# Transformer layer with two attention kinds, gated output and embedding term

A Trainium2 kernel in Tile, and a series of changes to it. Each change is traced through the code, then its result is given.

The kernel keeps activations as feature-by-token tiles in two token halves and splits the fp32 operands of its dense products into an F32R high part and a remainder, so that three matmuls stand for one dense product. PE accumulates into PSUM tags "dn", "z", "t" and "o", ScalarE and VectorE evacuate and split, and DMA queues move weights in and spill intermediates to DRAM tiles. Generators in `urgent`, `jobs` and `beside` are advanced by `step()` between matmuls, which interleaves both attention kinds and the background sums with the dense products. The later gate and output products work on quarter blocks of the weights, with sums and differences of activation quarters held in reused `act` slots. Tracked reads and writes of each tile become semaphore waits, and each tag hands out its `bufs` slots in the order of first writes.

## The inputs

The reference program's inputs, by name, type and shape:

~~~text
x: float32 [1, 1024, 2048]
p: float32 [1, 1, 1024, 256]
g_pre: float32 [1, 2048]
w_in: float32 [1, 2048, 7184]
w_a2: float32 [1, 16, 512]
b_a: float32 [1, 512]
g_gla_head: float32 [1, 256]
w_out: float32 [1, 2048, 2048]
g_post: float32 [1, 2048]
w_ple_gate: float32 [1, 2048, 2048]
b_ple_gate: float32 [1, 2048]
w_ple_proj: float32 [1, 256, 2048]
~~~

## The kernel

This version passes the check below. Parts that the changes do not touch are left out, as marked.

~~~python
from collections import deque
import functools
import heapq
import itertools
import numpy as np
import concourse.bass as bass
from concourse import mybir
from concourse._compat import with_exitstack
F32 = mybir.dt.float32
F32R = mybir.dt.float32r
U8 = mybir.dt.uint8
U16 = mybir.dt.uint16
AF = mybir.ActivationFunctionType
ALU = mybir.AluOpType
P = 128
D = 2048
T = 1024
HT = 512
KT = D // P
HALVES = (0, 1)
GLA_HEADS = 4
SB_HEADS = 8
DK = 128
TAU = 16.0
EPS = 1e-6
PLE = 256
LEVELS = (64, 32, 16, 8, 4, 2, 1)
OFF_GQ, OFF_GK, OFF_GV, OFF_GG, OFF_LR = 0, 512, 1024, 2048, 3072
OFF_SQ, OFF_SK, OFF_SV, OFF_SG = 3088, 4112, 5136, 6160
def unit_offsets():
    offs = []
    for h in range(GLA_HEADS):
        offs += [OFF_GK + P * h, OFF_GQ + P * h, OFF_GV + 2 * P * h, OFF_GV + 2 * P * h + P]
    for h in range(SB_HEADS):
        offs += [OFF_SK + P * h, OFF_SQ + P * h, OFF_SV + P * h]
    return offs
RATE_GLA = 1.0
W0, W1, W2 = 3, 6, 1
RATE_SB = 0.9
W3 = 4
V_MID, V_END, VW = ("X", "X"), ("E", "E"), 3
L1, L2, PERIOD = 8, 8, 5
W = 2 * HT
KP = KT // 2
LAG = 10
RATE_BG = 0.5
RATE_TAIL = 1.1
LAST_11 = 4
PACE_QKV, PACE_TAIL = 15, 4
@with_exitstack
def layer(ctx, tc, xT, w_in, w_gate, w_lr, w_a2, b_a, g_pre, g_head, w_out, g_post,
          w_g, b_g, w_p, pT, ident, masks, sel_in, out):
    nc = tc.nc
    V, A, G, PE = nc.vector, nc.scalar, nc.gpsimd, nc.tensor
    dma = nc.sync.dma_start
    dma2 = nc.sync.dma_start
    const = ctx.enter_context(tc.tile_pool(name="const", bufs=1))
    def gap(pool, n):
        pool.tile([P, n // 4], F32, name=f"gap{len(gaps)}")
        gaps.append(n)
    gaps = []
    gap(const, 128)
    act = ctx.enter_context(tc.tile_pool(name="act", bufs=1))
    top = ctx.enter_context(tc.tile_pool(name="top", bufs=1, side="right"))
    gap(top, 224)
    w_open = tc.tile_pool(name="w", bufs=4, side="right")
    wpool = w_open.__enter__()
    dram = ctx.enter_context(tc.tile_pool(name="dram", bufs=1, space=bass.MemoryType.DRAM))
    psum = ctx.enter_context(tc.tile_pool(name="psum", bufs=1, space=bass.MemoryType.PSUM))
    serial = [0]
    def nm(base):
        serial[0] += 1
        return f"{base}_{serial[0]}"
    def ps(tag):
        bufs = {"dn": 4, "z": 2, "t": 1, "o": 1}[tag]
        return psum.tile([P, HT], F32, tag=tag, name=nm(tag), bufs=bufs)
    def load_const(ap, dt=F32):
        t = const.tile(list(ap.shape), dt, name=nm("c"))
        dma(t, ap)
        return t
    def mm(o, lhsT, rhs, start, stop):
        PE.matmul(o, lhsT, rhs, start=start, stop=stop)
    def f(t):
        return t.bitcast(F32)
    A.preload_act_table_set("natural_log_exp_and_others")
    gpre_s = load_const(g_pre)
    gap(const, 192)
    ones_r = const.tile([P, P], F32R, name="ones_r")
    def split(hi, lo, src, eng=None):
        A.activation(hi, src, AF.Copy)
        (eng or V).tensor_tensor(lo, src, f(hi), op=ALU.subtract)
    def raw_tile():
        return wpool.tile([P, HT], F32, tag="raw", name=nm("raw"), bufs=2)
    new_raw = [raw_tile]
    turn_raw = [0]
    lo_eng = [V]
    def wload(src):
        n = src.shape[-1]
        with tc.high_priority(offset=700):
            raw = new_raw[turn_raw[0] % len(new_raw)]()
            turn_raw[0] += 1
            hi = wpool.tile([P, HT], F32R, tag="hi", name=nm("hi"))
            lo = wpool.tile([P, HT], F32R, tag="lo", name=nm("lo"))
            dma(raw[:, :n], src)
            split(hi[:, :n], lo[:, :n], raw[:, :n], lo_eng[turn_raw[0] % len(lo_eng)])
        return hi, lo
    def act_wide(hf, kp):
        return (act.tile([P, W], F32R, tag=f"h{hf}_{kp}", name=nm("ah")),
                act.tile([P, W], F32R, tag=f"l{hf}_{kp}", name=nm("al")))
    def part(t, k):
        return t[:, (k % 2) * HT:(k % 2 + 1) * HT]
    def parts(pairs):
        return [tuple(part(t, i) for t in pair) for pair in pairs for i in range(2)]
    def dense(wsrc, acts, halves, evac):
        out_ps = {hf: ps("dn") for hf in halves}
# ... lines 116 to 134 left out
    def advance(queue):
        while queue:
            if next(queue[0], None) is not None:
                return True
            queue.popleft()
        return False
    def step():
        advance(urgent)
        pace[0] += 1
        if pace[0] % pace[1] == 0:
            advance(beside)
        rate[0] += rate[1]
        while rate[0] >= 1.0:
            rate[0] -= 1.0
            advance(jobs)
    def column_sums(z, src, hi, lo):
        split(hi, lo, src)
        mm(z, ones_r, hi, True, False)
        mm(z, ones_r, lo, False, True)
    def rsqrt_mean(acc, n, dst, new):
        z = ps("z")
        column_sums(z, acc, new(F32R), new(F32R))
        a, y, t = new(), new(), new()
        V.tensor_scalar(a, z, 1.0 / n, EPS, op0=ALU.mult, op1=ALU.add)
        A.activation(y, a, AF.Ln)
        A.activation(y, y, AF.Exp, scale=-0.5)
        V.tensor_tensor(t, y, y, op=ALU.mult)
        V.tensor_tensor(t, t, a, op=ALU.mult)
        V.tensor_scalar(t, t, -0.5, 1.5, op0=ALU.mult, op1=ALU.add)
        V.tensor_tensor(dst, y, t, op=ALU.mult)
    def new_rstd(hf):
        return const.tile([P, HT], F32, tag=f"rstd{hf}", name=nm("rstd"))
    rstd = {}
    def U(n):
        return [w_in[n, q] for q in range(4)]
    x_act = {hf: [None] * KT for hf in HALVES}
    pair = {}
    acc = {}
    lr_ps = {0: ps("t"), 1: ps("o")}
    first = [{hf: ps("dn") for hf in HALVES} for _ in range(2)]
    with tc.tile_pool(name="start", bufs=1) as sp:
        ones = sp.tile([P, P], F32, name="ones")
        V.memset(ones, 1.0)
        V.tensor_copy(ones_r, ones)
        warm = ps("z")
        for _ in range(14):
            mm(warm[:, :P], ones, ones, True, True)
        lr_raw = sp.tile([P, KT, 16], F32, name="lr_raw")
        lr_w = sp.tile([P, KT, 32], F32, name="lr_w")
        dma(lr_raw, w_lr)
        G.memset(lr_w, 0.0)
        V.tensor_tensor(lr_w[:, :, :16], lr_raw,
                        gpre_s.rearrange("p (k o) -> p k o", o=1).to_broadcast([P, KT, 16]), op=ALU.mult)
        raws = {hf: [] for hf in HALVES}
        squares_left = deque()
        def square(hf, k, raw):
            if k == 0:
                acc[hf] = new_rstd(hf)
                A.activation(acc[hf], raw, AF.Square)
                return
            sq = sp.tile([P, HT], F32, tag=f"sq{hf}", name=nm("sq"), bufs=2)
            A.activation(sq, raw, AF.Square)
            (V if hf == 0 else G).tensor_tensor(acc[hf], sq, acc[hf], op=ALU.add)
        for q in range(4):
            w = [wload(w_in[n, q]) for n in range(2)]
            for kk in range(4):
                k = 4 * q + kk
                sl = slice(kk * P, (kk + 1) * P)
                for hf in HALVES:
                    raw = sp.tile([P, HT], F32, tag="xraw", name=nm("xraw"), bufs=20)
                    dma(raw, part(xT[hf, k // 2], k))
                    raws[hf].append(raw)
                    if k % 2 == 0:
                        pair[hf] = act_wide(hf, k // 2)
                    ah, al = (part(t, k) for t in pair[hf])
                    x_act[hf][k] = (ah, al)
                    A.activation(ah, raw, AF.Copy, scale=gpre_s[:, k:k + 1])
                    V.scalar_tensor_tensor(al, raw, gpre_s[:, k:k + 1], f(ah), op0=ALU.mult,
                                           op1=ALU.subtract)
                    squares_left.append((hf, k, raw))
                    if len(squares_left) > LAG:
                        square(*squares_left.popleft())
                    for n in range(2):
                        mm(first[n][hf], w[n][0][:, sl], ah, k == 0, False)
                        mm(first[n][hf], w[n][1][:, sl], ah, False, False)
                        mm(first[n][hf], w[n][0][:, sl], al, False, k == KT - 1)
                    if kk == 3:
                        for g in range(4):
                            PE.matmul(lr_ps[hf][32 * g:32 * g + 32], lr_w[:, 4 * q + g], raws[hf][4 * q + g],
                                      start=q == 0, stop=q == 3, tile_position=(0, 32 * g))
        idn, gpost_s, bg_s, ba_s, ghead_s = (load_const(a) for a in (ident, g_post, b_g, b_a, g_head))
        gap(const, 64)
        while squares_left:
            square(*squares_left.popleft())
    o_d = [[dram.tile([P, W], F32, name=f"o_d{kp}_{hf}") for kp in range(KP)] for hf in HALVES]
    og_d = [[dram.tile([P, W], F32, name=f"og_d{n}_{hf}") for n in range(KP)] for hf in HALVES]
    keep = ctx.enter_context(tc.tile_pool(name="keep", bufs=1, reuse_waits="tile"))
    with tc.tile_pool(name="att", bufs=1, reuse_waits="tile") as ap:
        BUFS = {"u": 12, "E": 2, "X": 2, "s": 2, "q": 1, "v": 1, "b": 1, "st": 2, "o": 1, "eb": 4}
        GLA_BUFS = {"a2": 1, "a2h": 1, "a2c": 1, "lr": 1, "kt": 1, "o2": 1, "mask": 1}
        SB_BUFS = {"E2": 2, "s2": 2}
        own = [tc.tile_pool(name="gla", bufs=1, reuse_waits="tile")]
        own.append(own[0].__enter__())
        def to_sb():
            own[0].__exit__(None, None, None)
            own[0] = tc.tile_pool(name="sb", bufs=1, reuse_waits="tile")
            own[1] = own[0].__enter__()
        def at(tag, shape=(P, HT), dt=F32):
            pool, bufs = (ap, BUFS[tag]) if tag in BUFS else (own[1], {**GLA_BUFS, **SB_BUFS}[tag])
            return pool.tile(list(shape), dt, tag=tag, name=nm(tag), bufs=bufs)
        eb_gap = []
        lrT = at("lr", dt=F32R)
        mask_s = at("mask", (P, P + 640), U8)[:, :P + 512]
        sel = at("E")
        dma(sel[:, :P + 2], sel_in)
        sel_r = at("X", (P, P), F32R)
        V.tensor_copy(sel_r, sel[:, :P])
        pick = const.tile([P, 2], F32, name="pick")
# ... lines 253 to 258 left out
        def evac_plain(dst, scale=None):
            def go(hf, p):
                dst[hf] = at("u")
                if scale is None:
                    V.tensor_tensor(dst[hf], p, rstd[hf], op=ALU.mult)
                else:
                    V.scalar_tensor_tensor(dst[hf], p, scale, rstd[hf], op0=ALU.mult, op1=ALU.mult)
            return go
        def evac_turned(dst, parts):
            def go(hf, p):
                vt = at("v")
                V.tensor_tensor(vt, p, rstd[hf], op=ALU.mult)
                if parts == 1:
                    dst[hf] = at("u")
                else:
                    dst[hf] = (at("u", dt=F32R), at("u", dt=F32R))
                urgent.append(turn(vt, dst[hf], parts))
            return go
        def turn_by_dma(src, n, mid, tag):
            pl = at(mid, (P, 2 * n), U16)
            A.activation(pl.rearrange("p (two n) -> p two n", two=2),
                         src.bitcast(U16)[:, :2 * n].rearrange("p (n two) -> p two n", two=2), AF.Copy)
            tt = at(tag, (P, 2 * n), U16)
            nc.sync.dma_start(tt.rearrange("p (c t) -> p c t", t=P), pl, transpose=True)
            return tt.rearrange("p (two c t) -> p two c t", two=2, t=P)
        def turn(vt, dst, parts):
            w = turn_by_dma(vt, HT, V_MID[parts - 1], V_END[parts - 1])
            for _ in range(VW):
                yield 1
            full = dst if parts == 1 else at("o")
            V.tensor_copy(full.bitcast(U16).rearrange("p (c t two) -> p two c t", c=4, two=2), w)
            if parts == 2:
                split(*dst, full)
            yield 1
        def ch(t, c):
            return t[:, c * P:(c + 1) * P]
        def gla(h, kp, qp, vp):
# ... lines 296 to 302 left out
            S = None
            for hf in HALVES:
# ... lines 305 to 336 left out
                def cut(t, hl):
                    r = t.rearrange("p (n two h) -> p n two h", two=2, h=hl)
                    return r[:, :, 0, :], r[:, :, 1, :]
# ... lines 340 to 353 left out
                def upper(t, hl):
                    r = t.rearrange("p (c n two h) -> p c n two h", c=4, two=2, h=hl)
                    return r[:, :, :, 1, :]
                def mask(i, hl):
                    n = 64 // hl
                    m = mask_s[:, P + i * 64:P + (i + 1) * 64].rearrange("p (o n h) -> p o n h", o=1, h=hl)
                    return m.to_broadcast([P, 4, n, hl])
                def level(li, x):
                    hl = LEVELS[li]
                    z = ps("z")
                    n = P - hl
                    for c in range(4):
                        mm(z[:n, c * 64:(c + 1) * 64].rearrange("p (n h) -> p n h", h=hl), ch(x, c)[:, :n],
                           cut(ch(x, c), hl)[1], True, True)
                    V.copy_predicated(upper(sc[:n], hl), mask(li, hl)[:n],
                                      z[:n, :256].rearrange("p (c n h) -> p c n h", c=4, h=hl))
                def sums(src):
                    n = src.shape[-1]
                    hi, lo = at("X", dt=F32R), at("E", dt=F32R)
                    split(hi[:, :n], lo[:, :n], src)
                    return hi[:, :n], lo[:, :n]
                def add_up(hi, lo):
                    n = hi.shape[-1]
                    z = ps("z")
                    mm(z[:, :n], ones_r, hi, True, False)
                    mm(z[:, :n], ones_r, lo, False, True)
                    return z
                def prep_diag():
                    e = at("E")
                    V.tensor_tensor(e, k, q, op=ALU.mult)
                    return sums(e)
                def put_diag(x):
                    c4 = "p (c t) -> p c t"
                    V.copy_predicated(sc.rearrange(c4, c=4),
                                      mask_s[:, :P].rearrange(c4, c=1).to_broadcast([P, 4, P]),
                                      add_up(*x).rearrange(c4, c=4))
                def prep_one():
                    e = at("E", (P, 256))
                    b_lo, b_hi = (v[:, :, 0] for v in cut(b, 1))
                    V.tensor_tensor(e, b_hi, b_lo, op=ALU.subtract)
                    A.activation(e, e, AF.Exp, scale=1.0 / TAU)
                    V.tensor_tensor(e, e, cut(k, 1)[0][:, :, 0], op=ALU.mult)
                    V.tensor_tensor(e, e, cut(q, 1)[1][:, :, 0], op=ALU.mult)
                    return sums(e)
                def put_one(x):
                    z = add_up(*x)[:, :256].rearrange("p (c n h) -> p c n h", c=4, h=1)
                    V.copy_predicated(upper(sc, 1), mask(6, 1), z)
                def prep_two():
                    x_lo, x_hi = cut(factors(2), 2)
                    e = at("E")
                    e3 = e.rearrange("p (s n h) -> p s n h", s=2, h=2)
                    V.tensor_tensor(e3[:, 0], x_lo, x_hi, op=ALU.mult)
                    V.tensor_tensor(e3[:, 1], x_lo[:, :, ::-1], x_hi, op=ALU.mult)
                    return sums(e)
                def put_two(x):
                    z = add_up(*x).rearrange("p (s c n h) -> p s c n h", s=2, c=4, h=2)
                    V.copy_predicated(upper(sc, 2), mask(5, 2), z[:, 0])
                    V.copy_predicated(upper(sc, 2), mask(7, 2), z[:, 1])
# ... lines 412 to 431 left out
                for pr in range(2):
                    op = ps("o").rearrange("p (v t) -> p v t", v=2)
                    for c in (2 * pr, 2 * pr + 1):
# ... lines 435 to 439 left out
                        if not (hf == 1 and c == 3):
# ... lines 441 to 449 left out
                            S = S1
# ... lines 451 to 463 left out
                for dv in range(2):
                    V.scalar_tensor_tensor(ot[dv], ot[dv], ghead_s[:, dv:dv + 1], r,
                                           op0=ALU.mult, op1=ALU.mult)
                    dma2(part(o_d[hf][h], dv), ot[dv])
        def sb():
            scale = float(P) ** -0.5
            tick = [0]
            later = []
            def pause(n):
                for _ in range(n):
                    tick[0] += 1
                    while later and later[0][0] <= tick[0]:
                        heapq.heappop(later)[2]()
                    yield 1
            def at_tick(t, fn):
                heapq.heappush(later, (tick[0] + t, len(order), fn))
                order.append(0)
            order = []
            items = [(hf, pr, c0) for hf in HALVES for pr in range(2)
                     for c0 in range(HT * hf, -1, -HT)]
            for h in range(SB_HEADS):
                while h not in sb_ready or (h == 0 and urgent):
                    yield from pause(1)
                kp, qp, vp = sb_ready.pop(h)
                if h == 0:
                    to_sb()
                kh, kl, qs, carry, accum = {}, {}, {}, {}, {}
                for hf, tag in ((0, "b"), (1, "q")):
                    kh[hf] = at(tag, dt=F32R)
                    kl[hf] = at("u", dt=F32R)
                    split(kh[hf], kl[hf], kp[hf])
                    yield from pause(1)
                def query(hf, qi):
                    if (hf, qi) not in qs and qi < 4:
                        t = at("st", (P, 256), F32R)
                        split(t[:, :P], t[:, P:], ch(qp[hf], qi))
                        qs[hf, qi] = t
                    return qs.get((hf, qi))
                def scores(hf, qi, c0):
                    S = (4 * hf + qi + 1) * P
                    n = min(S, c0 + HT) - c0
# ... lines 505 to 510 left out
                    kq = at("X", (P, HT + 64))[:, :HT + 1]
                    tag = "E2" if qi % 2 else "E"
                    sg = at(tag)
                    A.activation(kq[:, :n], z[:, :n], AF.Sigmoid, scale=-scale)
                    A.activation(sg[:, :n], z[:, :n], AF.Sigmoid, scale=scale)
                    if c0 == HT * hf:
                        G.memset(kq[:, n:n + 1], 1.0)
                        for t, fill in ((kq, 1.0), (sg, 0.0)):
                            G.affine_select(out=t[:, n - P:n], in_=t[:, n - P:n],
                                            pattern=[[-1, P]], compare_op=ALU.is_gt,
                                            fill=fill, base=0, channel_multiplier=1)
                    else:
                        V.tensor_copy(kq[:, n:n + 1], carry[qi])
                    rev = kq[:, 0:n][:, ::-1]
# ... lines 525 to 543 left out
                def values(h, vp, accum, item, g, last, w):
# ... lines 545 to 548 left out
                    for i in range(2):
# ... lines 550 to 553 left out
                        wi = slice(256 * i, 256 * i + m)
                        begin = c0 == HT * hf and c == 0
                        mm(reg, vh, wh[:, wi], begin, False)
                        mm(reg, vl, wh[:, wi], False, False)
                        mm(reg, vh, wl[:, wi], False, last and i == 1)
                    if last and pr == 1:
                        ot = at("o")
                        o4 = ot.rearrange("p (a j t) -> p a j t", a=2, j=2)
                        a4 = op.rearrange("p (a j t) -> p a j t", a=2, j=2)
                        for j in range(2):
                            A.activation(o4[:, :, j], a4[:, :, 1 - j], AF.Copy)
                        dma2(part(o_d[hf][4 + h // 2], h), ot)
                for item in items:
                    hf, pr, c0 = item
                    rows = [scores(hf, 2 * pr, c0)]
                    yield from pause(1)
                    rows.insert(0, scores(hf, 2 * pr + 1, c0))
                    groups = rows[0][1] // 256
                    for g in range(groups):
                        w = []
                        at_tick(L1 + 2 * g, functools.partial(turned, w, g, rows))
                        at_tick(L1 + L2 + 2 * g, functools.partial(
                            values, h, vp, accum, item, g, c0 == 0 and g == groups - 1, w))
                    yield from pause(PERIOD)
            while later:
                yield from pause(1)
        sb_ready = {}
        def norm_first(hf):
            for _ in range(8 if hf == 0 else 1):
                yield 1
            tags = iter("ssEEv")
            rsqrt_mean(acc[hf], D, acc[hf], lambda dt=F32: at(next(tags), dt=dt))
            rstd[hf] = acc[hf]
            for i in range(2):
                t = heads[0][i][hf]
                V.tensor_tensor(t, t, rstd[hf], op=ALU.mult)
        def low_rank(hf):
            rows, rest = slice(64 * hf, 64 * hf + 64), slice(64 * hf + 32, 64 * hf + 64)
            t, hi, lo = at("v"), at("s", dt=F32R), at("s", dt=F32R)
            V.tensor_tensor(t, lr_ps[hf], rstd[hf], op=ALU.mult)
            split(hi, lo, t)
            for _ in range(W3):
                yield 1
# ... lines 597 to 601 left out
        sx_d = {n: [dram.tile([P, W], F32, name=f"{n}x_d{i}") for i in range(4)] for n in ("S1", "S2", "S3", "S4")}
        def x_sums():
            def x_part(hf, k):
                t = at("u")
                dma2(t, part(xT[hf, k // 2], k))
                return t
            def keep(name, k, t):
                dma2(part(sx_d[name][k // 2], k), t)
            for k in range(8):
                g, g8 = gpre_s[:, k:k + 1], gpre_s[:, k + 8:k + 9]
                s1, a21 = x_part(1, k + 8), x_part(1, k)
                A.activation(s1, s1, AF.Copy, scale=g8)
# ... lines 614 to 631 left out
        for u, (h, i) in enumerate(flat):
            dst = heads[h][i]
            if i == 1 and h < GLA_HEADS:
                ev = evac_plain(dst, float(DK) ** -0.5)
            elif i >= 2:
                ev = evac_turned(dst, 1 if h < GLA_HEADS else 2)
            else:
                ev = evac_plain(dst)
            if u == 5:
                beside.append(x_sums())
            if u < 2:
                for hf in HALVES:
                    with tc.high_priority(offset=1500):
                        dst[hf] = at("u")
                        A.activation(dst[hf], first[u][hf], AF.Copy, scale=1.0 if u == 0 else float(DK) ** -0.5)
                if u == 1:
                    urgent.extend(job(hf) for job in (norm_first, low_rank) for hf in HALVES)
            else:
                dense(U(u), x_act, HALVES, ev)
            if i == len(heads[h]) - 1:
                if h < GLA_HEADS:
                    jobs.append(gla(h, heads[h][0], heads[h][1], heads[h][2:]))
                else:
                    sb_ready[h - GLA_HEADS] = heads[h]
                    if h == GLA_HEADS:
                        jobs.append(sb())
                    rate[1] = RATE_SB if h > GLA_HEADS else rate[1]
        u1_d = dram.tile([P, W], F32, name="u1_d")
        c11_d = [dram.tile([P, W], F32, name=f"c11_d{i}") for i in range(4)]
        g_sets = {"S1": [], "S2": []}
        def x_set(name, hf):
            for k in range(8):
                t = at("u")
                dma2(t, part(sx_d[name][k // 2], k))
                yield 1
                if k % 2 == 0:
                    wides = act_wide(hf, k // 2)
                pair = tuple(part(x, k) for x in wides)
                split(*pair, t)
                g_sets[name].append(pair)
        def small_product(a, src, evac):
            p = ps("dn")
            for q in range(2):
                hi, lo = wload(part(src, q))
                for kk in range(4):
                    k = 4 * q + kk
                    sl = slice(kk * P, (kk + 1) * P)
                    ah, al = a[k]
                    mm(p, hi[:, sl], ah, k == 0, False)
                    mm(p, lo[:, sl], ah, False, False)
                    mm(p, hi[:, sl], al, False, k == 7)
                    if k % 2:
                        step()
            with tc.high_priority(offset=300):
                evac(p)
        u1_s = {}
        def keep_u1(j):
            def go(p):
                if j < 6:
                    if j % 2 == 0:
                        u1_s[j // 2] = keep.tile([P, W], F32, tag="ar", name=nm("ar"), bufs=3)
                    A.activation(part(u1_s[j // 2], j), p, AF.Copy)
                    return
                u1_s[j] = at("u")
                A.activation(u1_s[j], p, AF.Copy)
                dma2(part(u1_d, j), u1_s[j])
            return go
        def keep_11(j, new):
            def go(p):
                t = new()
                V.tensor_tensor(t, p, part(u1_s[j // 2], j) if j < 6 else u1_s[j], op=ALU.add)
                dma2(part(c11_d[j // 2], j), t)
            return go
        while beside:
            advance(beside)
        rate[1], pace[1] = RATE_TAIL, PACE_TAIL
        beside.append(x_set("S2", 1))
        for j in range(8):
            small_product(x_act[0][:8], w_gate[0, 0, j], keep_u1(j))
        while beside:
            advance(beside)
        beside.append(x_set("S1", 0))
        order_11 = (6, 7, 0, 1, 2, 3, 4, 5)
        for j in order_11[:8 - LAST_11]:
            small_product(x_act[0][8:], w_gate[1, 0, j], keep_11(j, lambda: at("u")))
        while urgent or jobs or beside:
            advance(beside)
            advance(urgent) or advance(jobs)
        own[0].__exit__(None, None, None)
    mp = ctx.enter_context(tc.tile_pool(name="mix", bufs=1, reuse_waits="tile"))
    late = [None]
    def mt(tag, bufs, n=W, dt=F32, name=None):
        pool = keep if tag == "ar" else mp if tag in ("wr", "wh", "wl", "cw") else late[0]
        return pool.tile([P, n], dt, tag=tag, name=nm(name or tag), bufs=bufs)
    cw = {}
    def at_cw(j):
        if j % 2 == 0:
            cw[0] = mt("cw", 1)
        return part(cw[0], j)
    for j in order_11[8 - LAST_11:]:
        small_product(x_act[0][8:], w_gate[1, 0, j], keep_11(j, lambda: at_cw(j)))
    w_open.__exit__(None, None, None)
    late[0] = ctx.enter_context(tc.tile_pool(name="late", bufs=1, reuse_waits="tile", side="right"))
    if True:
        slots = [[(1, kp) for kp in range(4, 8)], [(1, kp) for kp in range(4)], [(0, kp) for kp in range(4)]]
        def drams(name, n):
            return [dram.tile([P, W], F32, name=f"{name}{i}") for i in range(n)]
        def state(which):
            return [act.tile([P, W], F32, tag=f"{which}0_{kp}", name=nm("st")) for kp in range(4, 8)]
        def to_slot(s, i, raw):
            pair = act_wide(*slots[s][i])
            split(*pair, raw)
            return pair
        spare = itertools.cycle((("ar", 3), ("ar", 3), ("ar", 3), ("cw", 1)))
        def staged(src):
            t = mt(*next(spare))
            dma2(t, src)
            return t
        def job(gen):
            jobs.append(gen)
        def drain():
            while jobs:
                advance(jobs)
        def add(dst, a, b):
            V.tensor_tensor(dst, a, b, op=ALU.add)
        def sub(dst, a, b):
            V.tensor_tensor(dst, a, b, op=ALU.subtract)
        def wload2(src):
            raw = mt("wr", 4)
            dma(raw, src)
            return raw
        def wsplit(raw):
            hi, lo = mt("wh", 3, dt=F32R), mt("wl", 3, dt=F32R)
            split(hi, lo, raw)
            return hi, lo
        ahead = functools.partial(tc.high_priority, offset=700)
        soon = functools.partial(tc.high_priority, offset=300)
        def product(a, w, mid=None, at=4):
            p = ps("dn")
            hi, lo = w
            for k in range(8):
                sl = slice(k * P, (k + 1) * P)
                ah, al = a[k]
                mm(p, hi[:, sl], ah, k == 0, False)
                mm(p, lo[:, sl], ah, False, False)
                mm(p, hi[:, sl], al, False, k == 7)
                if mid and k == at:
                    mid()
                step()
            return p
        st_u, st_v = state("h"), state("l")
        def u(j):
            return part(st_u[j // 2], j)
        def v(j):
            return part(st_v[j // 2], j)
        sets = {}
        def fill(name, slot, make):
            pairs = []
            for i in range(4):
                raw = make(i)
                yield 1
                pairs.append(to_slot(slot, i, raw))
                yield 1
            sets[name], sets[name + " pairs"] = parts(pairs), pairs
        def plain(src):
            return lambda i: staged(src[i])
        def both(a, b, op):
            def make(i):
                x, y = staged(a[i]), staged(b[i])
                op(x, x, y)
                return x
            return make
# ... lines 804 to 823 left out
        def squares(hf, c):
            if hf not in squared:
                squared[hf] = mt("acc", 1)
                A.activation(squared[hf], c, AF.Square)
                return
            sq = mt("sq", 1)
            A.activation(sq, c, AF.Square)
            add(squared[hf], sq, squared[hf])
# ... lines 832 to 848 left out
        def stream(hf, kp, c):
            x = staged(xT[hf, kp])
            for n in (2 * kp, 2 * kp + 1):
                V.scalar_tensor_tensor(part(c, n), part(c, n), gpost_s[:, n:n + 1], r[hf],
                                       op0=ALU.mult, op1=ALU.mult)
            add(c, c, x)
            dma2(h_d[hf][kp], c)
            yield 1
        wide = {}
        def gate(n, hf, p, other):
            key = n // 8, hf
            if n % 2 == 0:
                wide[key] = mt("ev", 4)
            z = wide[key]
            with soon():
                add(part(z, n), p, other)
            if n % 2 == 0:
                return
            finish(z, hf, n // 2)
        def finish(z, hf, kp):
            o, g = staged(o_d[hf][kp]), mt("sq", 1)
            z3 = z.rearrange("p (a t) -> p a t", a=2)
            V.tensor_tensor(z3, z3, rstd[hf].rearrange("p (o t) -> p o t", o=1).to_broadcast([P, 2, HT]),
                            op=ALU.mult)
            A.activation(g, z, AF.Silu)
            V.tensor_tensor(z, g, o, op=ALU.mult)
            dma2(og_d[hf][kp], z)
        def gates_11():
            for i in range(4):
                finish(staged(c11_d[i]), 0, i)
                yield 1
        t2_d, t3_d = drams("g2_d", 8), drams("g3_d", 8)
        dma2(st_u[3], u1_d)
        for j in range(8):
            with ahead():
                b11, t1, t2 = (wload2(w_gate[kh, nh, j]) for kh, nh in ((0, 0), (0, 1), (1, 1)))
                sub(t1, t1, b11)
                sub(t2, t1, t2)
                w2, w1 = wsplit(t2), wsplit(t1)
                add(b11, b11, t2)
                dma2(t2_d[j], t2)
                dma2(t3_d[j], b11)
            p = product(g_sets["S2"], w2)
            with soon():
                add(u(j), p, part(u1_s[j // 2], j) if j < 6 else u(j))
            p = product(g_sets["S1"], w1)
            with soon():
                add(v(j), p, u(j))
        drain()
        job(fill("S3", 1, plain(sx_d["S3"])))
        job(fill("S4", 2, plain(sx_d["S4"])))
        job(gates_11())
        for j in range(8):
            with ahead():
                t4, t2 = wload2(w_gate[1, 0, j]), wload2(t2_d[j])
                add(t4, t4, t2)
                w = wsplit(t4)
            p = product(x_act[1][8:], w)
            with soon():
                add(u(j), p, u(j))
        drain()
# ... lines 910 to 915 left out
        drain()
        job(fill("A11", 0, plain(og_d[0])))
        for j in range(8):
            with ahead():
# ... lines 920 to 922 left out
        drain()
        st_u, st_v = state("h"), state("l")
        job(sums_12())
        for j in range(8):
            with ahead():
                w = wsplit(wload2(w_out[0, 0, j]))
            p = product(sets["A11"], w)
            with soon():
                A.activation(u(j), p, AF.Copy)
                if j % 2:
                    A.dma_start(m_d[j // 2], st_u[j // 2])
        drain()
        job(fill("S3", 0, both(og_d[1], og_d[0], sub)))
        for j in range(8):
            with ahead():
                b11, t1, t2 = (wload2(w_out[kh, nh, j]) for kh, nh in ((0, 0), (0, 1), (1, 1)))
                sub(t1, t1, b11)
                sub(t2, t1, t2)
                w2, w1 = wsplit(t2), wsplit(t1)
                add(b11, b11, t2)
                dma2(t2_d[j], t2)
                dma2(t3_d[j], b11)
            p = product(sets["S2"], w2)
            with soon():
# ... lines 947 to 950 left out
        drain()
        job(fill("A22", 1, plain(og_d[1][4:])))
        job(fill("A12", 2, plain(og_d[0][4:])))
        for j in range(8):
            with ahead():
                w = wsplit(wload2(t3_d[j]))
            p = product(sets["S3"], w)
            with soon():
                if j % 2 == 0:
                    c = mt("ev", 4)
                add(part(c, j), p, v(j))
                add(u(j), p, u(j))
                if j % 2:
# ... lines 964 to 978 left out
        def stream_1(half, slot):
            pairs = []
            for i in range(4):
                c = staged(c_d[1][4 + i]) if half else st_u[i]
                yield from stream(1, 4 * half + i, c)
                pairs.append(to_slot(slot, i, c))
                yield 1
            sets[half] = parts(pairs)
        norm(1)
        job(stream_1(0, 1))
        for j in range(8):
# ... lines 990 to 992 left out
            with soon():
                if j % 2 == 0:
                    c = staged(m_d[j // 2])
                add(part(c, j), p, part(c, j))
                if j % 2:
                    dma2(c_d[0][j // 2], c)
                    squares(0, c)
        drain()
        job(stream_1(1, 2))
        for j in range(8):
            with ahead():
# ... lines 1004 to 1007 left out
                if j % 2:
                    squares(0, st_v[j // 2])
        drain()
        p_act, pw, res, pw_tags = {}, {}, {}, itertools.cycle("ztzo")
        def load_p(hf):
            raw = staged(pT[hf])
            hi, lo = mt("sq", 1, dt=F32R, name="ph"), mt("acc", 1, dt=F32R, name="pl")
            split(hi, lo, raw)
            p_act[hf] = parts([(hi, lo)])
        def embed(n, hf):
            def go():
                if hf not in p_act:
                    load_p(hf)
                wr, wh, wl = mt("pr", 1, 256), mt("ph", 1, 256, F32R), mt("pl", 1, 256, F32R)
                with tc.high_priority(offset=400):
                    dma2(wr, w_p[n])
                    split(wh, wl, wr)
                z = ps(next(pw_tags))
                for k in range(2):
                    sl = slice(k * P, (k + 1) * P)
                    ah, al = p_act[hf][k]
                    mm(z, wh[:, sl], ah, k == 0, False)
                    mm(z, wl[:, sl], ah, False, False)
                    mm(z, wh[:, sl], al, False, k == 1)
                pw[n, hf] = z
            return go
        def gated(n, hf, p, other, last=False):
            key = n // 8, hf
            if n % 2 == 0:
                wide[key] = mt("ev", 4)
                res[key] = staged(h_d[hf][n // 2])
            t, h = part(wide[key], n), res[key]
            add(t, p, other)
            g = mt("g", 1, HT)
            A.activation(g, t, AF.Sigmoid, bias=bg_s[:, n:n + 1])
            V.tensor_tensor(t, pw.pop((n, hf)), g, op=ALU.mult)
            if last:
                add(t, t, part(h, n))
                dma2(part(out[hf, n // 2], n), t)
            elif n % 2:
                add(wide[key], wide[key], h)
                dma2(out[hf, n // 2], wide[key])
        def stream_0():
            norm(0)
            load_p(1)
            s2 = []
            for i in range(4):
                c = staged(c_d[0][i])
                yield from stream(0, i, c)
                yield from stream(0, i + 4, st_v[i])
                a = staged(h_d[1][i])
                add(st_v[i], st_v[i], c)
# ... lines 1060 to 1080 left out
        def make_4(i):
            a = staged(h_d[1][4 + i])
            for t in sets["pairs2"][i]:
                add(a, a, f(t))
            return a
# ... lines 1086 to 1124 left out
def units(w):
    n = w.shape[1] // P
    w = w.reshape(4, 4, P, n, P)
    return np.ascontiguousarray(w.transpose(3, 0, 2, 1, 4)).reshape(n, 4, P, 4 * P)
def quarters(w):
    w = w.reshape(2, 8, P, 2, 8, P)
    return np.ascontiguousarray(w.transpose(0, 3, 4, 2, 1, 5)).reshape(2, 2, 8, P, 8 * P)
def columns(v):
    return np.ascontiguousarray(v.reshape(-1, P).T)
def kernel(x, p, g_pre, w_in, w_a2, b_a, g_gla_head, w_out, g_post, w_ple_gate, b_ple_gate,
# ... lines 1135 to 1138 left out
    def c(a):
        return np.ascontiguousarray(np.asarray(a))
    def tokens(a):
        k = a.shape[1] // P
        return c(a.T.reshape(k // 2, 2, P, 2, HT).transpose(3, 0, 2, 1, 4)).reshape(2, k // 2, P, W)
# ... lines 1144 to 1156 left out
    ins = {
        "xT": tokens(np.asarray(x)[0]),
        "w_in": units(wi),
        "w_gate": quarters(np.concatenate([w[:, OFF_GG:OFF_GG + D // 2], w[:, OFF_SG:OFF_SG + D // 2]], axis=1)),
        "w_lr": c(w[:, OFF_LR:OFF_LR + 16].reshape(KT, P, 16).transpose(1, 0, 2)),
        "w_a2": c(a2),
        "b_a": columns(np.asarray(b_a)[0]),
        "g_pre": columns(np.asarray(g_pre)[0]),
        "g_head": columns(np.asarray(g_gla_head)[0]),
        "w_out": quarters(np.asarray(w_out)[0]),
        "g_post": columns(np.asarray(g_post)[0]),
        "w_g": quarters(np.asarray(w_ple_gate)[0]),
        "b_g": columns(np.asarray(b_ple_gate)[0]),
        "w_p": c(np.asarray(w_ple_proj)[0].reshape(2, P, KT, P).transpose(2, 1, 0, 3)).reshape(KT, P, 256),
        "pT": tokens(np.asarray(p)[0, 0])[:, 0],
        "ident": eye.astype(np.float32),
        "masks": lvl.reshape(P, -1),
        "sel_in": np.concatenate([(j[:, None] % 16 == j % 16), j[:, None] % 32 < 16,
                                  j[:, None] % 32 >= 16], axis=1).astype(np.float32),
    }
    nc = bacc.Bacc("TRN2", target_bir_lowering=False, num_devices=1,
                   dynamic_dma_scratch_size=1024)
    args = {n: nc.dram_tensor(n, a.shape, mybir.dt.from_np(a.dtype), kind="ExternalInput").ap()
            for n, a in ins.items()}
    out = nc.dram_tensor("out", (2, KP, P, W), F32, kind="ExternalOutput").ap()
    with tile.TileContext(nc) as tc:
        layer(tc, *args.values(), out)
    r = run_bass_kernel_spmd(nc, [ins], core_ids=[0])
    o = np.asarray(r.results[0]["out"])
    o = o.reshape(2, KP, P, 2, HT)
    return np.ascontiguousarray(o.transpose(0, 4, 1, 3, 2)).reshape(1, T, D)
~~~

## The check

Each version is built for the chip and then run in the instruction-level simulator with its race detector on. The run must end, and the outputs must be finite and agree with the reference within bounds. A version can fail by a data race (a PSUM bank conflict among them), a semaphore race, a deadlock, NaN or inf, wrong values, a read of memory that it has not written, or a refusal by the build. The simulator fills memory that was never written with NaN and refuses most reads of bytes that still belong to an earlier tile. Tile gives a tile its slot at its first write; tiles of one tag take their slots in the order in which the code first writes them, while other ready work may be reordered; a deadlock over slots is found when the kernel is built.

## Change 1, to the kernel above

~~~diff
--- before.py
+++ after.py
@@ -579,9 +579,9 @@
                 yield from pause(1)
         sb_ready = {}
         def norm_first(hf):
-            for _ in range(8 if hf == 0 else 1):
-                yield 1
-            tags = iter("ssEEv")
+            for _ in range(4 if hf == 0 else 2):
+                yield 1
+            tags = iter("XEXEX")
             rsqrt_mean(acc[hf], D, acc[hf], lambda dt=F32: at(next(tags), dt=dt))
             rstd[hf] = acc[hf]
             for i in range(2):
~~~

The change shortens the first wait and lengthens the second in `norm_first`, and draws the five temporaries of `rsqrt_mean` from tags "X" and "E" instead of "s", "E" and "v". Two things are to be checked: whether `a` and `t` can both hold "X" slots given the lifetime of `sel_r`, and whether `rstd[hf]` is set before any evacuation or `low_rank` reads it.

`BUFS` gives tag "X" two slots. `V.tensor_copy(sel_r, sel[:, :P])` takes one. `sel_in` has ones where `j[:, None] % 16 == j % 16`, the matrix that adds the four 32-row strips which `tile_position=(0, 32 * g)` leaves in `lr_ps[hf]`. Those strips are still apart in `low_rank`'s `V.tensor_tensor(t, lr_ps[hf], rstd[hf], op=ALU.mult)`, so `sel_r` is needed after that line and keeps its slot through `norm_first`.

With "XEXEX", `hi`, `a` and `t` of `rsqrt_mean` are "X" tiles. `hi` frees the second slot after its `ones_r` matmul, and `a` takes it. `V.tensor_tensor(t, y, y, op=ALU.mult)` then needs a third. `a` is released after `V.tensor_tensor(t, t, a, op=ALU.mult)`, which needs `t`. `sel_r` is released after work that needs `rstd[0]`, whose last write reads `t`. Both slots wait for `t`, and `t` waits for a slot.

In code order `rstd[0]` is now set on the fifth `urgent` advance instead of the ninth, and `rstd[1]` on the seventh instead of the tenth, so that place holds. The circle at `t` is a deadlock.

Verdict: it deadlocks.

Result: the version deadlocked.

~~~text
DeadlockException: Deadlock detected!
Tile a2_613_3056 (needed by I-3059, InstDMACopy from kernel.py::299) is waiting for a slot of tag 'a2' of pool 'gla' (bufs=1); all of that tag's slots are held by a2_413_2087.
Tile a2c_415_2089 (needed by I-2094, InstTensorScalarPtr from kernel.py::302) is waiting for a slot of tag 'a2c' of pool 'gla' (bufs=1); all of that tag's slots are held by a2c_217_1127.
Tile X_156_780 (needed by I-784, InstTensorTensor from kernel.py::161) is waiting for a slot of tag 'X' of pool 'att' (bufs=2); all of that tag's slots are held by X_137_694, X_154_778.
Tile dn_205_1057 (needed by I-1065, InstMatmult from kernel.py::82) is waiting for a slot of tag 'dn' of pool 'psum' (bufs=4); all of that tag's slots are held by dn_143_727, dn_144_728, dn_183_919, dn_184_920.
[cut]
~~~

## Change 2, to the kernel above

~~~diff
--- before.py
+++ after.py
@@ -83,7 +83,8 @@
     def f(t):
         return t.bitcast(F32)
     A.preload_act_table_set("natural_log_exp_and_others")
-    gpre_s = load_const(g_pre)
+    gpre_s = const.tile(list(g_pre.shape), F32, name=nm("c"))
+    G.dma_start(gpre_s, g_pre)
     gap(const, 192)
     ones_r = const.tile([P, P], F32R, name="ones_r")
     def split(hi, lo, src, eng=None):
@@ -181,10 +182,7 @@
             mm(warm[:, :P], ones, ones, True, True)
         lr_raw = sp.tile([P, KT, 16], F32, name="lr_raw")
         lr_w = sp.tile([P, KT, 32], F32, name="lr_w")
-        dma(lr_raw, w_lr)
         G.memset(lr_w, 0.0)
-        V.tensor_tensor(lr_w[:, :, :16], lr_raw,
-                        gpre_s.rearrange("p (k o) -> p k o", o=1).to_broadcast([P, KT, 16]), op=ALU.mult)
         raws = {hf: [] for hf in HALVES}
         squares_left = deque()
         def square(hf, k, raw):
@@ -202,7 +200,8 @@
                 sl = slice(kk * P, (kk + 1) * P)
                 for hf in HALVES:
                     raw = sp.tile([P, HT], F32, tag="xraw", name=nm("xraw"), bufs=20)
-                    dma(raw, part(xT[hf, k // 2], k))
+                    with tc.high_priority(offset=2000 if k == 0 and hf == 0 else 0):
+                        dma(raw, part(xT[hf, k // 2], k))
                     raws[hf].append(raw)
                     if k % 2 == 0:
                         pair[hf] = act_wide(hf, k // 2)
@@ -218,6 +217,11 @@
                         mm(first[n][hf], w[n][0][:, sl], ah, k == 0, False)
                         mm(first[n][hf], w[n][1][:, sl], ah, False, False)
                         mm(first[n][hf], w[n][0][:, sl], al, False, k == KT - 1)
+                    if (k, hf) == (1, 1):
+                        dma(lr_raw, w_lr)
+                        V.tensor_tensor(lr_w[:, :, :16], lr_raw,
+                                        gpre_s.rearrange("p (k o) -> p k o", o=1).to_broadcast([P, KT, 16]),
+                                        op=ALU.mult)
                     if kk == 3:
                         for g in range(4):
                             PE.matmul(lr_ps[hf][32 * g:32 * g + 32], lr_w[:, 4 * q + g], raws[hf][4 * q + g],
~~~

The change loads `gpre_s` from the GpSimd queue, raises the priority of the first `xraw` load, and moves the `w_lr` load and its product into the loop after `k` = 1. Two things are to be checked: whether `lr_w` holds the scaled weights over its zeros before the first `lr_ps` matmul reads it, and whether every reader of `gpre_s` waits for its load.

`G.memset(lr_w, 0.0)` writes all 32 columns of the 16 blocks of `lr_w`. The product stands under `if (k, hf) == (1, 1):`, the fourth of 32 passes, after `dma(lr_raw, w_lr)`, and writes columns 0 to 15 of all 16 blocks at once. The first matmul on `lr_w[:, 4 * q + g]` stands under `if kk == 3:` in the seventh pass, `k` = 3 and `hf` = 0. Memset, product and matmul touch the same bytes in that code order, so the tracked dependencies make VectorE wait for GpSimd and PE wait for VectorE.

`G.dma_start(gpre_s, g_pre)` writes the whole tile ahead of every printed reader, among them `A.activation(ah, raw, AF.Copy, scale=gpre_s[:, k:k + 1])`. The queue changes and the dependency stays. The Trainium skill ("DMA: Bandwidth & Descriptors") states that a DMA issued from GpSimd counts all 16 engines and that the full 16 means the data has landed; readers wait for that.

The load raised by `offset=2000` is also the first write of tag "xraw", so slot order is unchanged.

Verdict: it passes the check.

Result: the version passed the check.

## Change 3, on top of change 2

~~~diff
--- before.py
+++ after.py
@@ -894,14 +894,13 @@
                 dma2(t3_d[j], b11)
             p = product(g_sets["S2"], w2)
             with soon():
-                add(u(j), p, part(u1_s[j // 2], j) if j < 6 else u(j))
+                add(u(j), p, u(j))
             p = product(g_sets["S1"], w1)
             with soon():
                 add(v(j), p, u(j))
         drain()
         job(fill("S3", 1, plain(sx_d["S3"])))
         job(fill("S4", 2, plain(sx_d["S4"])))
-        job(gates_11())
         for j in range(8):
             with ahead():
                 t4, t2 = wload2(w_gate[1, 0, j]), wload2(t2_d[j])
@@ -934,7 +933,7 @@
             with soon():
                 A.activation(u(j), p, AF.Copy)
                 if j % 2:
-                    A.dma_start(m_d[j // 2], st_u[j // 2])
+                    dma2(m_d[j // 2], st_u[j // 2])
         drain()
         job(fill("S3", 0, both(og_d[1], og_d[0], sub)))
         for j in range(8):
~~~

The change adds `u(j)` for every `j` in the `S2` product, where `j` < 6 added `u1_s` before, drops the `gates_11` job, and stores `m_d` through `dma2`. Two things are to be checked: whether `u(j)` in `st_u` holds the kept first product for all eight `j` when it is read, and whether the first four `og_d[0]` tiles are written before `fill("A11", ...)` reads them.

`keep_u1` puts the first product in two places. For `j` < 6 it copies into `part(u1_s[j // 2], j)`, three "ar" tiles of `keep`. For `j` = 6 and 7 it goes through `u1_d`, and `dma2(st_u[3], u1_d)` brings that pair into `st_u[3]`. `state("h")` makes `st_u` four new `act` tiles on tags `h0_4` to `h0_7`, whose slots held the high parts of `x_act[0][8:]` from `act_wide`.

At `j` = 0 the new `add(u(j), p, u(j))` reads the first half of `st_u[0]`. This add is itself the first write of that half, so its input was not written and the bytes are still those of the earlier "ah" tile. The simulator refuses the read. The same holds through `j` = 5; only 6 and 7 are filled. A chip would add stale activations.

Deleting `job(gates_11())` is a second fault: its four stores to `og_d[0][0]` through `og_d[0][3]` are gone when `fill("A11", 0, plain(og_d[0]))` loads them. That fill is queued after this loop, so the `st_u[0]` read is likely met first.

Verdict: it reads memory that it has not written, or goes out of bounds.

Result: the version read memory that it had not written, or went out of bounds.

~~~text
RuntimeError: Attempt to read data for sbuf tensor st_2442_11515 (id: 2105) accessed memory that's potentially conflicting with
  - ah_66_357 (line 109, id: 68)
~~~
